# A change to a kernel

A Trainium2 kernel in Tile for eight cores. Each change is traced through the code before it is run; then its result is given, and at the end why.

## The inputs

From the reference program:

~~~python
D_MODEL = 1024
BATCH = 1
SEQ = 2048
DEPTH = 2
CHUNK = 64
PLE_DIM = 256
N_A = DEPTH // 2
N_B = DEPTH - N_A
POOL_WINDOWS = (2, 4, 8, 16)
N_POOL_GROUPS = len(POOL_WINDOWS)
POOL_GROUP_DIM = D_MODEL // N_POOL_GROUPS
POOL_WMAX = max(POOL_WINDOWS)
SB_HEADS = 16
SB_HEAD_DIM = D_MODEL // SB_HEADS
SB_SCALE = SB_HEAD_DIM ** -0.5
Q_BLOCK = 128
EPS = 1e-6
kernel_name = "yoco_pool_stickbreaking_hybrid"
_drawn_inputs = setup_float32
def setup_float32(seed: int = 0) -> dict:
    key = jax.random.key(0)
    ks = jax.random.split(key, 20)
    D, C = D_MODEL, POOL_GROUP_DIM
    f32 = jnp.float32
    def nrm(k, shape, fan_in, gain=1.0):
        return jax.random.normal(k, shape, f32) * (gain * fan_in ** -0.5)
    def gain(k, shape):
        return 1.0 + 0.05 * jax.random.normal(k, shape, f32)
    return {
        "x": jax.random.normal(ks[0], (BATCH, SEQ, D), f32),
        "p": jax.random.normal(ks[1], (DEPTH, BATCH, SEQ, PLE_DIM), f32),
        "a_norm": gain(ks[2], (N_A, D)),
        "a_w_in": nrm(ks[3], (N_A, D, 2 * D), D),
        "a_w_group": nrm(ks[4], (N_A, N_POOL_GROUPS, C, C), C),
        "a_scale": gain(ks[5], (N_A, D)),
        "a_w_out": nrm(ks[6], (N_A, D, D), D, 0.5),
        "kv_norm": gain(ks[7], (D,)),
        "w_kv": nrm(ks[8], (D, 2 * D), D),
        "k_norm": gain(ks[9], (SB_HEAD_DIM,)),
        "b_norm": gain(ks[10], (N_B, D)),
        "b_w_in": nrm(ks[11], (N_B, D, 2 * D), D),
        "b_q_norm": gain(ks[12], (N_B, SB_HEAD_DIM)),
        "b_w_out": nrm(ks[13], (N_B, D, D), D, 0.5),
        "ple_w": nrm(ks[14], (DEPTH, PLE_DIM, D), PLE_DIM, 0.5),
        "ple_gate_w": nrm(ks[15], (DEPTH, D, D), D),
    }
def setup_float32(seed=0):
    import zlib
    import numpy as np
    out = dict(_drawn_inputs(seed))
    spreads = {}
    factors = {'a_norm': 3.169,
     'a_scale': 4.426,
     'kv_norm': 6.002,
     'k_norm': 8.0,
     'b_norm': 5.954,
     'b_q_norm': 8.0}
    for name, (base, spread) in spreads.items():
        noise = np.random.default_rng([zlib.crc32(name.encode()), seed]).standard_normal(out[name].shape)
        drawn = base * np.exp(spread * noise) if base else spread * noise
        out[name] = __import__('jax').numpy.asarray(drawn.astype(out[name].dtype))
    for name, factor in factors.items():
        out[name] = (out[name] * factor).astype(out[name].dtype)
    return out
def setup_inputs():
    return {k: jnp.asarray(v).astype(jnp.bfloat16) for k, v in setup_float32(0).items()}
~~~

## The kernel

This version passes the check below.

~~~python
import numpy as np
import ml_dtypes
import concourse.bass as bass
import concourse.tile as tile
from concourse import mybir
from contextlib import ExitStack
F32 = mybir.dt.float32
BF16 = mybir.dt.bfloat16
F16 = mybir.dt.float16
I32 = mybir.dt.int32
ACT = mybir.ActivationFunctionType
ALU = mybir.AluOpType
AX = mybir.AxisListType
PSUM = bass.MemoryType.PSUM
D = 1024
KT = 8
EPS = 1e-6
NC = 8
GROUPS = [list(range(8))]
WINDOWS = (2, 4, 8, 16)
def input_shard_spec() -> dict[str, tuple]:
    return {}
SEG = 64
ORD = (0, 4, 1, 5, 2, 6, 3, 7)
def _band_tables():
    t = np.arange(128)[None, :]
    s = np.arange(128)[:, None]
    k = np.arange(16)[:, None]
    th = np.arange(16)[None, :]
    def one(first, segs):
        size = 128 // segs
        main = np.zeros((128, 4, 128), np.float32)
        halo = np.zeros((32, 4, segs, 16), np.float32)
        out = np.zeros((128, 640), np.float32)
        for g, w in enumerate(WINDOWS):
            cnt = np.minimum(t + 1, w) if first else np.full_like(t, w)
            main[:, g] = np.where((s <= t) & (s > t - w) & (s // size == t // size), 1.0 / cnt, 0.0) - (s == t)
            if not first:
                for x in range(segs):
                    lo = 16 * (x + 2 - segs)
                    halo[lo:lo + 16, g, x] = np.where(k - 16 > th - w, 1.0 / w, 0.0)
        out[:, 0:512] = main.reshape(128, 512)
        out[:32, 512:512 + 64 * segs] = halo.reshape(32, 64 * segs)
        return out
    return np.concatenate([one(c == 0, 1) for c in range(NC)] + [one(False, 2)], axis=0)
def _const_table():
    ident = np.eye(128, dtype=np.float32)
    flip = ident[::-1].copy()
    swap = np.roll(ident, SEG, axis=0)
    flip64 = flip @ swap
    p = np.arange(128)[:, None]
    c = np.arange(128)[None, :]
    mask = np.where(c <= p, -1e30, 0.0)
    step = np.where(p == c + 1, 1.0, 0.0) - ident
    ones = np.where(p == 0, 1.0, 0.0) + 0.0 * c
    edge = np.where((p == 0) & (c == 127), 1.0, 0.0)
    bf = np.concatenate([mask, swap @ mask, ident], axis=1).astype(ml_dtypes.bfloat16).view(np.uint16)
    hf = np.concatenate([ident, flip, flip64, swap, step, ones, edge, swap @ step, swap @ ones, swap @ edge],
                        axis=1).astype(np.float16).view(np.uint16)
    return np.concatenate([bf, hf], axis=1).view(ml_dtypes.bfloat16)
def kernel(tc: tile.TileContext, ins: dict, outs: list) -> None:
    nc = tc.nc
    out = outs[0]
    bands_d = nc.inline_tensor(_band_tables().astype(np.float16), name="bands")
    const_d = nc.inline_tensor(_const_table(), name="consts")
    pid = nc.sync.partition_id()
    outer, stage_a = ExitStack(), ExitStack()
    def pool(es, name, bufs, **kw):
        return es.enter_context(tc.tile_pool(name=name, bufs=bufs, **kw))
    cp = pool(outer, "const", 1)
    kp = pool(outer, "keep", 1)
    sp = pool(outer, "small", 2)
    b1p = pool(outer, "b1", 2)
    bk = pool(outer, "b1keep", 1)
    psB = pool(outer, "psB", 2, space=PSUM)
    wa = pool(stage_a, "wA", 1)
    aa = pool(stage_a, "actA", 1)
    psA = pool(stage_a, "psA", 3, space=PSUM)
    consts = cp.tile([128, 13 * 128], BF16, name="consts_sb")
    nc.scalar.dma_start(out=consts[:, 256:512], in_=const_d[:, 256:512])
    ident = consts[:, 256:384]
    masks = [consts[:, 128 * n:128 * n + 128] for n in range(2)]
    (ident16, flip16, flip64, swap16, step16, ones16, edge16, step16s, ones16s, edge16s) = [
        consts[:, 128 * n:128 * n + 128].bitcast(F16) for n in range(3, 13)]
    band_sb = [cp.tile([128, 640], F16, name=f"band{h}") for h in range(2)]
    grow = cp.tile([32, 128], BF16, name="grow")
    hrow = cp.tile([2, 128], BF16, name="hrow")
    for n, src in enumerate([ins["a_norm"][0, :], ins["a_scale"][0, :], ins["b_norm"][0, :], ins["kv_norm"][:]]):
        nc.scalar.dma_start(out=grow[8 * n:8 * n + 8, :], in_=src.rearrange("(kt p) -> kt p", p=128))
    x_sb = [aa.tile([128, D], BF16, name=f"x{h}") for h in range(2)]
    xh_sb = [aa.tile([128, D], BF16, name=f"xo{h}", tag=f"sg{h}") for h in range(2)]
    warm = cp.tile([128, 1], F32, name="warm")
    nc.vector.memset(warm[:], 0.0)
    nc.scalar.activation(warm[:], warm[:], ACT.Sigmoid)
    for h in range(2):
        for q in range(1, 4):
            nc.gpsimd.memset(xh_sb[h][32 * q:32 * q + 32, :], 0.0)
    def rows(dst, src, h):
        if h == 0:
            nc.sync.dma_start(out=dst[:, :], in_=src[bass.ds(pid * 128, 128), :])
        else:
            for x in range(2):
                nc.sync.dma_start(out=dst[64 * x:64 * x + 64, :], in_=src[bass.ds(pid * 64 + 1024 + 512 * x, 64), :])
    def load_x(h):
        rows(x_sb[h], ins["x"][0], h)
        if h == 0:
            prev = (pid + 15) % 16
            nc.sync.dma_start(out=xh_sb[h][0:32, :], in_=ins["x"][0, bass.ds(prev * 128 + 96, 32), :])
        else:
            for x in range(2):
                nc.sync.dma_start(out=xh_sb[h][16 * x:16 * x + 16, :],
                                  in_=ins["x"][0, bass.ds(pid * 64 + 1008 + 512 * x, 16), :])
    def load_w(p_, src, cols, name, splits=1, after=None):
        w = p_.tile([128, src.shape[0] // 128, cols], BF16, tag=name, name=name)
        v = src.rearrange("(kt p) n -> p kt n", p=128)
        step = cols // splits
        for s in range(splits):
            ld = nc.sync.dma_start(out=w[:, :, s * step:(s + 1) * step], in_=v[:, :, s * step:(s + 1) * step])
            if after is not None:
                tc.add_manual_dep(ld.ins, after.ins.name,
                                  mybir.DependencyInfo(mybir.DependencyClass.Sync, mybir.DependencyReason.DATA),
                                  reason="load behind the exchange")
        return w
    load_x(0)
    nc.sync.dma_start(out=band_sb[0][:], in_=bands_d[bass.ds(pid * 128, 128), :])
    w_in = wa.tile([128, KT, 2048], BF16, name="w_in")
    w_in_v = ins["a_w_in"][0].rearrange("(kt p) n -> p kt n", p=128)
    for s in range(4):
        nc.sync.dma_start(out=w_in[:, :, s * 512:(s + 1) * 512], in_=w_in_v[:, :, s * 512:(s + 1) * 512])
        if s == 0:
            load_x(1)
            nc.sync.dma_start(out=band_sb[1][:], in_=bands_d[1024:1152, :])
    w_grp = wa.tile([128, 4, 2, 256], BF16, name="w_grp")
    nc.sync.dma_start(out=w_grp[:], in_=ins["a_w_group"][0].rearrange("g (ct p) d -> p g ct d", p=128))
    w_out = load_w(wa, ins["a_w_out"][0], D, "w_out", 2)
    p_sb = []
    for h in range(2):
        pt = aa.tile([128, 256], BF16, name=f"p0{h}")
        rows(pt, ins["p"][0, 0], h)
        p_sb.append(pt)
    for n, src in enumerate([ins["k_norm"].rearrange("(o h p) -> o h p", o=1, h=1),
                             ins["b_q_norm"].rearrange("o (h p) -> o h p", h=1)]):
        nc.sync.dma_start(out=hrow[n:n + 1, :].rearrange("o (h p) -> o h p", h=2), in_=src.to_broadcast([1, 2, 64]))
    ple0 = load_w(wa, ins["ple_w"][0], D, "ple0")
    gate0 = load_w(wa, ins["ple_gate_w"][0], D, "gate0", 2)
    nc.sync.dma_start(out=consts[:, 512:], in_=const_d[:, 512:])
    nc.sync.dma_start(out=consts[:, 0:256], in_=const_d[:, 0:256])
    w4r = bk.tile([128, KT, 512], BF16, name="w4r", tag="kv")
    w4 = kp.tile([128, KT, 512], F16, name="w4")
    for n, (src, off) in enumerate([
        (ins["b_w_in"][0], 0), (ins["w_kv"], 0), (ins["w_kv"], 1024), (ins["b_w_in"][0], 1024),
    ]):
        v = src.rearrange("(kt p) n -> p kt n", p=128)
        nc.sync.dma_start(out=w4r[:, :, n * 128:(n + 1) * 128], in_=v[:, :, bass.ds(pid * 128 + off, 128)])
    ple1 = load_w(kp, ins["ple_w"][1], D, "ple1")
    p1_sb = []
    for h in range(2):
        pt = kp.tile([128, 256], BF16, name=f"p1{h}")
        rows(pt, ins["p"][1, 0], h)
        p1_sb.append(pt)
    zeros = cp.tile([128, 1], F32, name="zeros")
    nc.gpsimd.memset(zeros[:], 0.0)
    gps0 = psA.tile([128, 1024], BF16, tag="d0", name="gT")
    nc.tensor.transpose(gps0[:, 0:32], grow[:], ident[0:32, 0:32])
    gains = cp.tile([128, 32], F32, name="gains")
    nc.vector.tensor_copy(gains[:], gps0[:, 0:32])
    a_norm, a_scale = gains[:, 0:8], gains[:, 8:16]
    def rsqrt(ss, n, inv, tag):
        v = sp.tile([128, n], F32, name="rs_v", tag=f"{tag}v")
        nc.vector.tensor_scalar(v[:], ss, inv, EPS, op0=ALU.mult, op1=ALU.add)
        y = sp.tile([128, n], I32, name="rs_y", tag=f"{tag}y")
        nc.vector.tensor_scalar(y[:], v[:].bitcast(I32), -0.5, float(0x5F3759DF), op0=ALU.mult, op1=ALU.add)
        yf = y[:].bitcast(F32)
        t = sp.tile([128, n], F32, name="rs_t", tag=f"{tag}t")
        for _ in range(2):
            nc.vector.scalar_tensor_tensor(t[:], yf, -0.5, v[:], op0=ALU.mult, op1=ALU.mult)
            nc.vector.tensor_tensor(t[:], t[:], yf, op=ALU.mult)
            nc.vector.scalar_tensor_tensor(yf, t[:], 1.5, yf, op0=ALU.add, op1=ALU.mult)
        return yf
    def transposes(src, perm, dst_ps, n=KT):
        for kt in range(n):
            nc.tensor.transpose(dst_ps[:, kt * 128:(kt + 1) * 128], src[:, kt * 128:(kt + 1) * 128], perm)
    class Stream:
        def __init__(self, act, ps, sfx):
            self.act, self.ps, self.sfx = act, ps, sfx
            self.n = 0
        def sb(self, shape, dtype, tag, name=None):
            self.n += 1
            return self.act.tile(shape, dtype, tag=f"{tag}{self.sfx}", name=f"{name or tag}{self.sfx}_{self.n}")
        def d(self, dtype=F32):
            self.n += 1
            return self.ps.tile([128, 512 if dtype == F32 else 1024], dtype, tag=f"d{self.sfx}",
                                name=f"d{self.sfx}_{self.n}")
    def phase_a(h, S):
        stat = cp.tile([128, 2], F32, name=f"statA{h}")
        nc.vector.memset(stat[:], 1.0)
        junk = S.sb([128, D], BF16, "xab")
        junk2 = S.sb([128, D], BF16, "hn")
        nc.vector.tensor_tensor_reduce(junk[:], x_sb[h][:], x_sb[h][:], 1.0, 0.0, ALU.mult, ALU.add, stat[:, 0:1])
        nc.scalar.activation(junk2[0:32, :], xh_sb[h][0:32, :], ACT.Square, accum_out=stat[0:32, 1:2])
        rA = rsqrt(stat[:], 2, 1.0 / D, f"rA{h}")
        segs = 1 + h
        hw = 640 + 64 * segs
        bs = S.sb([128, 768], F16, "xs")
        nc.vector.tensor_scalar(bs[:, 0:512], band_sb[h][:, 0:512], rA[:, 0:1], None, op0=ALU.mult)
        nc.vector.tensor_scalar(bs[:, 640:hw], band_sb[h][:, 512:hw - 128], rA[:, 1:2], None, op0=ALU.mult)
        nc.vector.tensor_scalar(bs[:, 512:640], ident16, rA[:, 0:1], None, op0=ALU.mult)
        yield "stat"
        hpT = S.sb([128, KT, 512], F16, "hpT")
        for kt in range(KT):
            ps = S.d()
            nc.tensor.matmul(ps[:], lhsT=x_sb[h][:, kt * 128:(kt + 1) * 128], rhs=bs[:, 0:512],
                             start=True, stop=False, skip_group_check=True)
            nc.tensor.matmul(ps[:].rearrange("p (g t) -> p g t", g=4 * segs)[:, :, 0:16],
                             lhsT=xh_sb[h][:, kt * 128:(kt + 1) * 128],
                             rhs=bs[:, 640:hw].rearrange("p (g t) -> p g t", g=4 * segs),
                             start=False, stop=True, skip_group_check=True)
            if kt % 2:
                nc.scalar.activation(hpT[:, kt, :], ps[:], ACT.Copy, scale=a_norm[:, kt:kt + 1])
            else:
                nc.vector.tensor_scalar(hpT[:, kt, :], ps[:], a_norm[:, kt:kt + 1], None, op0=ALU.mult)
        yield "pool"
        hT = S.sb([128, KT, 128], F16, "hT")
        for q in range(2):
            tps = S.d()
            for kt in range(4 * q, 4 * q + 4):
                nc.tensor.matmul(tps[:, (kt % 4) * 128:(kt % 4) * 128 + 128], lhsT=x_sb[h][:, kt * 128:(kt + 1) * 128],
                                 rhs=bs[:, 512:640], start=True, stop=True)
            nc.vector.tensor_tensor(hT[:, 4 * q:4 * q + 4, :], tps[:].rearrange("p (a b) -> p a b", a=4),
                                    a_norm[:, 4 * q:4 * q + 4].unsqueeze(2).to_broadcast([128, 4, 128]), op=ALU.mult)
        yield "h"
        pooT = S.sb([128, KT, 128], F16, "pooT")
        for half in range(2):
            ps = S.d()
            for c in range(4):
                ct = half * 4 + c
                for kt in range(KT):
                    nc.tensor.matmul(ps[:, c * 128:(c + 1) * 128], lhsT=w_in[:, kt, ct * 128:(ct + 1) * 128],
                                     rhs=hpT[:, kt, (ct // 2) * 128:(ct // 2 + 1) * 128],
                                     start=kt == 0, stop=kt == KT - 1)
            nc.scalar.copy(pooT[:, half * 4:half * 4 + 4, :].rearrange("p a b -> p (a b)"), ps[:])
            yield f"u{half}"
        zs = S.sb([128, KT, 128], F16, "zs")
        for half in range(2):
            ps = S.d()
            for c in range(4):
                ct = half * 4 + c
                for kt in range(KT):
                    nc.tensor.matmul(ps[:, c * 128:(c + 1) * 128],
                                     lhsT=w_in[:, kt, 1024 + ct * 128:1024 + (ct + 1) * 128],
                                     rhs=hT[:, kt, :], start=kt == 0, stop=kt == KT - 1)
            zsl = zs[:, half * 4:half * 4 + 4, :]
            nc.scalar.activation(zsl.rearrange("p a b -> p (a b)"), ps[:], ACT.Sigmoid)
            for c in range(4):
                ct = half * 4 + c
                nc.vector.scalar_tensor_tensor(zs[:, ct, :], ps[:, c * 128:(c + 1) * 128],
                                               a_scale[:, ct:ct + 1], zs[:, ct, :], op0=ALU.mult, op1=ALU.mult)
            yield f"z{half}"
        yT = S.sb([128, KT, 128], F16, "hT")
        for half in range(2):
            ps = S.d()
            for c in range(4):
                dt_ = half * 4 + c
                g, dd = dt_ // 2, dt_ % 2
                for ct in range(2):
                    nc.tensor.matmul(ps[:, c * 128:(c + 1) * 128], lhsT=w_grp[:, g, ct, dd * 128:(dd + 1) * 128],
                                     rhs=pooT[:, 2 * g + ct, :], start=ct == 0, stop=ct == 1)
            nc.vector.tensor_tensor(yT[:, half * 4:half * 4 + 4, :].rearrange("p a b -> p (a b)"), ps[:],
                                    zs[:, half * 4:half * 4 + 4, :].rearrange("p a b -> p (a b)"), op=ALU.mult)
        yield "g"
        xa = S.sb([128, D], F32, "xa")
        xab = S.sb([128, D], BF16, "xab")
        for n in range(2):
            sl = slice(n * 512, (n + 1) * 512)
            ps = S.d()
            for kt in range(KT):
                nc.tensor.matmul(ps[:], lhsT=yT[:, kt, :], rhs=w_out[:, kt, sl], start=kt == 0, stop=kt == KT - 1)
            nc.vector.tensor_tensor(xa[:, sl], ps[:], x_sb[h][:, sl], op=ALU.add)
            nc.scalar.copy(xab[:, sl], xa[:, sl])
            yield f"o{n}"
        pps = S.d(BF16)
        transposes(p_sb[h], ident, pps, 2)
        pT = S.sb([128, 2, 128], BF16, "pT")
        nc.scalar.copy(pT[:].rearrange("p a b -> p (a b)"), pps[:, 0:256])
        tps = S.d(BF16)
        transposes(xab, ident, tps)
        xaT = S.sb([128, KT, 128], BF16, "pooT")
        flat = xaT[:].rearrange("p a b -> p (a b)")
        nc.vector.tensor_copy(flat[:, 0:512], tps[:, 0:512])
        nc.scalar.copy(flat[:, 512:1024], tps[:, 512:1024])
        yield "t"
        x1 = x1s[h] = kp.tile([128, D], F32, name=f"x1{h}")
        st = sp.tile([128, 2], F32, name=f"st{h}", tag=f"st{h}")
        junk = S.sb([128, D], BF16, "xab")
        for n in range(2):
            sl = slice(n * 512, (n + 1) * 512)
            gps = S.d()
            for kt in range(KT):
                nc.tensor.matmul(gps[:], lhsT=xaT[:, kt, :], rhs=gate0[:, kt, sl], start=kt == 0, stop=kt == KT - 1)
            sg = S.sb([128, 512], F32, "sg")
            nc.scalar.activation(sg[:], gps[:], ACT.Sigmoid)
            lps = S.d()
            for kt in range(2):
                nc.tensor.matmul(lps[:], lhsT=pT[:, kt, :], rhs=ple0[:, kt, sl], start=kt == 0, stop=kt == 1)
            nc.vector.tensor_tensor(sg[:], lps[:], sg[:], op=ALU.mult)
            nc.vector.tensor_tensor(x1[:, sl], xa[:, sl], sg[:], op=ALU.add)
            nc.scalar.activation(junk[:, sl], x1[:, sl], ACT.Square, accum_out=st[:, n:n + 1])
            yield f"G{n}"
        nc.vector.tensor_tensor(st[:, 0:1], st[:, 0:1], st[:, 1:2], op=ALU.add)
        r1 = rsqrt(st[:, 0:1], 1, 1.0 / D, f"r1{h}")
        yield "r"
        xn = S.sb([128, D], F16, "hn")
        tps = S.d(F16)
        xs = xss[h] = kp.tile([128, D], F16, name=f"xs{h}")
        for n in range(2):
            nc.vector.tensor_scalar(xn[:, n * 512:(n + 1) * 512], x1[:, n * 512:(n + 1) * 512], r1[:, 0:1], None,
                                    op0=ALU.mult)
        yield "n"
        for n in range(2):
            sl = slice(n * 512, (n + 1) * 512)
            transposes(xn[:, sl], flip16, tps[:, sl], 4)
            (nc.scalar.copy, nc.vector.tensor_copy)[n](xs[:, sl], tps[:, sl])
        yield "x"
    def exchange(dst, src, pattern, kind):
        with tc.collective(replica_groups=GROUPS, shared_outs=[dst], sems=1) as cc:
            (recv,) = cc.sems
            inc = cc.remote_dma_broadcast_einops(dst, src, remote_sem=recv, **{kind: pattern})
            cc.wait_inc(recv, inc, acquire=[dst], expected_ns=6500)
    for n in range(4):
        for kt in range(KT):
            gi = 16 if n in (0, 3) else 24
            nc.gpsimd.tensor_scalar(w4[:, kt, n * 128:(n + 1) * 128], w4r[:, kt, n * 128:(n + 1) * 128],
                                    gains[:, gi + kt:gi + kt + 1], 1.0, op0=ALU.mult, op1=ALU.mult)
    kvz = bk.tile([128, 3, 16, 128], F16, name="kv", tag="kv")
    kT, vv, zz = kvz[:, 0], kvz[:, 1], kvz[:, 2]
    qp = bk.tile([128, 16, 2, 128], F16, name="qp")
    qkn = [bk.tile([128, 2, 3, 128], F16, name=f"qkn{n}") for n in range(2)]
    for n in range(2):
        nc.gpsimd.memset(qkn[n][:], 0.0)
    xall = [kp.tile([128, 8, D], F16, name="xall0", tag="xall0"), None]
    x1s, xss = [None, None], [None, None]
    def rsqrt_ops(eng, ss, n, inv, tag):
        v = sp.tile([128, n], F32, name="rs_v", tag=f"{tag}v")
        y = sp.tile([128, n], I32, name="rs_y", tag=f"{tag}y")
        t = sp.tile([128, n], F32, name="rs_t", tag=f"{tag}t")
        yf = y[:].bitcast(F32)
        ops = [
            lambda: eng.tensor_scalar(v[:], ss, inv, EPS, op0=ALU.mult, op1=ALU.add),
            lambda: eng.tensor_scalar(y[:], v[:].bitcast(I32), -0.5, float(0x5F3759DF), op0=ALU.mult, op1=ALU.add),
        ]
        if eng is nc.gpsimd:
            ops.append(lambda: eng.tensor_scalar(v[:], v[:], -0.5, None, op0=ALU.mult))
        for _ in range(2):
            if eng is nc.gpsimd:
                ops += [
                    lambda: eng.tensor_tensor(t[:], yf, yf, op=ALU.mult),
                    lambda: eng.tensor_tensor(t[:], t[:], v[:], op=ALU.mult),
                    lambda: eng.tensor_scalar(t[:], t[:], 1.5, None, op0=ALU.add),
                    lambda: eng.tensor_tensor(yf, t[:], yf, op=ALU.mult),
                ]
            else:
                ops += [
                    lambda: eng.scalar_tensor_tensor(t[:], yf, -0.5, v[:], op0=ALU.mult, op1=ALU.mult),
                    lambda: eng.tensor_tensor(t[:], t[:], yf, op=ALU.mult),
                    lambda: eng.scalar_tensor_tensor(yf, t[:], 1.5, yf, op0=ALU.add, op1=ALU.mult),
                ]
        return ops, yf
    class B1:
        def __init__(self, g):
            self.g = g
            self.raw = b1p.tile([128, 2, 256], F32, name=f"raw{g}", tag="raw")
            self.sq = b1p.tile([128, 2, 256], F32, name=f"sq{g}", tag="sq", bufs=1)
            self.ps, self.sgz = [None, None], [None, None]
        def mm(self, a, part):
            i = 2 * self.g + a
            if part == 0:
                self.ps[a] = psB.tile([128, 512], F32, tag="d", name=f"b{self.g}{a}")
            for kt in range(4 * part, 4 * part + 4):
                if i < 8:
                    lhsT = xall[0][:, i, kt * 128:(kt + 1) * 128]
                else:
                    lhsT = self.rows[a][:, kt * 128:(kt + 1) * 128]
                self.last = nc.tensor.matmul(self.ps[a][:], lhsT=lhsT,
                                             rhs=w4[:, kt, :], start=kt == 0, stop=kt == KT - 1)
        def pack(self, a):
            i = 2 * self.g + a
            r, c = 2 * (i % 4), 64 if i < 12 else 0
            self.rows = getattr(self, "rows", {})
            self.rows[a] = pa.tile([128, D], F16, name=f"rows{i}", tag="rows", bufs=2)
            nc.gpsimd.tensor_copy(self.rows[a][:].rearrange("p (k r c) -> p k r c", k=KT, r=2),
                                  xall[1][:, r:r + 2, :].rearrange("p r (k c) -> p k r c", k=KT)[:, :, :, c:c + 64])
        def evac(self, a, eng):
            ps, slot = self.ps[a], 15 - 2 * self.g - a
            nc.scalar.copy(self.raw[:, a, :], ps[:, 0:256])
            if eng is nc.vector:
                nc.scalar.activation(self.sq[:, a, :], ps[:, 0:256], ACT.Square)
            nc.scalar.copy(kvz[:, 1:3, slot, :], ps[:, 256:512].rearrange("p (b c) -> p b c", b=2))
            self.sgz[a] = b1p.tile([128, 128], F32, name=f"sgz{self.g}{a}", tag="sgz")
            nc.scalar.activation(self.sgz[a][:], ps[:, 384:512], ACT.Sigmoid)
        def spread(self, a, eng):
            slot, raw = 15 - 2 * self.g - a, self.raw[:, a, :]
            if eng is not nc.vector:
                eng.tensor_tensor(self.sq[:, a, :], raw, raw, op=ALU.mult)
            (nc.gpsimd if self.g > 2 else eng).tensor_tensor(zz[:, slot, :], zz[:, slot, :], self.sgz[a][:], op=ALU.mult)
        def chain(self, eng):
            ssum = sp.tile([128, 8], F32, name=f"ssum{self.g}", tag="ssum")
            ops, rr = rsqrt_ops(eng, ssum[:], 8, 1.0 / 64, "rq")
            self.rr = rr.rearrange("p (a g) -> p a g", a=2)
            return [lambda: nc.vector.tensor_reduce(ssum[:], self.sq[:].rearrange("p a (g d) -> p (a g) d", d=64),
                                                    axis=AX.X, op=ALU.add)] + ops
        def norm(self, eng):
            qk = qkn[self.g % 2]
            for a in range(2):
                flat = qk[:, a].rearrange("p b c -> p (b c)")
                eng.tensor_tensor(
                    flat.rearrange("p (g d) -> p g d", d=64)[:, 0:4:3, :],
                    self.raw[:, a, 0:128].rearrange("p (g d) -> p g d", d=64),
                    self.rr[:, a, 0:2].unsqueeze(2).to_broadcast([128, 2, 64]), op=ALU.mult)
                eng.tensor_tensor(
                    qk[:, a, 2, :].rearrange("p (g d) -> p g d", d=64),
                    self.raw[:, a, 128:256].rearrange("p (g d) -> p g d", d=64),
                    self.rr[:, a, 2:4].unsqueeze(2).to_broadcast([128, 2, 64]), op=ALU.mult)
        def transpose(self):
            self.tps = psB.tile([128, 1024], F16, tag="d", name=f"bt{self.g}")
            for a in range(2):
                for w in range(3):
                    nc.tensor.transpose(self.tps[:, (a * 4 + w) * 128:(a * 4 + w + 1) * 128],
                                        qkn[self.g % 2][:, a, w, :], swap16 if w == 2 and self.g > 3 else ident16)
        def diff(self):
            self.dps = psT.tile([128, 512], F32, tag="t", name=f"dv{self.g}")
            for a in range(2):
                slot, o = 15 - 2 * self.g - a, self.dps[:, (1 - a) * 128:(2 - a) * 128]
                nc.tensor.matmul(o, lhsT=step16 if slot > 7 else step16s, rhs=vv[:, slot, :], start=a == 0, stop=slot == 15,
                                 skip_group_check=True)
                if slot < 15:
                    nc.tensor.matmul(o, lhsT=edge16 if slot > 6 else edge16s, rhs=vv[:, slot + 1, :], start=False, stop=True,
                                     skip_group_check=True)
        def keep_diff(self):
            lo = 14 - 2 * self.g
            nc.scalar.copy(dv[:, lo:lo + 2, :].rearrange("p a b -> p (a b)"), self.dps[:, 0:256])
        def place(self):
            t4 = self.tps[:].rearrange("p (a w t) -> p a w t", a=2, w=4)
            for a in range(2):
                slot = 15 - 2 * self.g - a
                nc.scalar.copy(qp[:, slot], t4[:, a, 0:2, :])
                self.placed = nc.scalar.activation(kT[:, slot, :], t4[:, a, 2, :], ACT.Copy, scale=gqk[:])
        def project_now(self):
            for a in range(2):
                self.mm(a, 0)
                self.mm(a, 1)
                self.evac(a, nc.vector)
                self.spread(a, nc.vector)
            self.finish_now(False)
        def finish_now(self, spread=True):
            if spread:
                for a in range(2):
                    self.spread(a, nc.vector)
            for op in self.chain(nc.vector):
                op()
            self.norm(nc.vector)
    S0, S1 = Stream(aa, psA, "0"), Stream(aa, psA, "1")
    hg = cp.tile([128, 2], F32, name="hg")
    gqk = cp.tile([128, 1], F32, name="gqk")
    streams = [phase_a(0, S0), phase_a(1, S1)]
    def run(h, names):
        for name in names.split():
            got = next(streams[h])
            assert got == name, (got, name)
    run(0, "stat pool h u0 u1 z0 z1 g o0 o1 t G0 G1 r n x")
    hps = psB.tile([128, 1024], BF16, tag="d", name="hT_")
    nc.tensor.transpose(hps[:, 0:2], hrow[:], ident[0:2, 0:2])
    nc.vector.tensor_copy(hg[:], hps[:, 0:2])
    nc.vector.tensor_tensor(gqk[:], hg[:, 0:1], hg[:, 1:2], op=ALU.mult)
    exchange(xall[0][:], xss[0][:], "R p f -> S p R f", "repeat")
    run(1, "stat pool h u0 u1 z0 z1 g o0 o1 t G0 G1")
    b1s = [B1(0)]
    b1s[0].project_now()
    with tc.issue_after(b1s[0].last.ins):
        run(1, "r n x")
    xs1 = xss[1]
    stage_a.close()
    rt = dict(reuse_waits="tile")
    bp = pool(outer, "B", 1, **rt)
    pP = pool(outer, "attP", 5, **rt)
    pa = pool(outer, "att", 4, **rt)
    pk = pool(outer, "keeps", 7, **rt)
    fp = pool(outer, "fin", 1, **rt)
    psT = pool(outer, "psT", 2, space=PSUM, **rt)
    psO = pool(outer, "psO", 2, space=PSUM, **rt)
    psL = pool(outer, "psL", 2, space=PSUM, **rt)
    xall[1] = bp.tile([128, 8, D], F16, name="xall1", tag="xall1")
    exchange(xall[1][:], xs1[:], "R p f -> S p R f", "repeat")
    dv = bp.tile([128, 16, 128], F16, name="dv")
    ysends = [bp.tile([128, 8, n], F16, name=f"ys{h}") for h, n in enumerate((128, 64, 64))]
    yrecvs = [bp.tile([128, 8, n], F16, name=f"yr{h}") for h, n in enumerate((128, 64, 64))]
    x1hl = [kp.tile([128, D], BF16, name=f"x1hl{n}", tag=f"xs{n}") for n in range(2)]
    class Final:
        def __init__(self, h):
            self.h = h
            self.pl = fp.tile([128, D], F32, name=f"pl{h}", tag=f"pl{h}")
            self.xb = fp.tile([128, D], F32, name=f"xb{h}", tag="xb")
            self.xab = fp.tile([128, D], BF16, name=f"xab{h}", tag="xab")
            self.xaT = fp.tile([128, KT, 128], BF16, name=f"xaT{h}", tag="xaT")
            self.pT = fp.tile([128, 256], BF16, name=f"pT{h}", tag="pT")
            self.res = [fp.tile([128, 512], BF16, name=f"res{h}{n}", tag=f"res{n}") for n in range(2)]
            self.ps = {}
        def embed(self):
            tps = psT.tile([128, 1024], BF16, tag="t", name="pt")
            transposes(p1_sb[self.h], ident, tps, 2)
            nc.scalar.copy(self.pT[:], tps[:, 0:256])
        def ple(self, n):
            ps = psB.tile([128, 512], F32, tag="d", name=f"ple{self.h}{n}")
            for kt in range(2):
                nc.tensor.matmul(ps[:], lhsT=self.pT[:, kt * 128:(kt + 1) * 128], rhs=ple1[:, kt, n * 512:(n + 1) * 512],
                                 start=kt == 0, stop=kt == 1)
            nc.scalar.copy(self.pl[:, n * 512:(n + 1) * 512], ps[:])
        def mm(self, what, n, k0, k1):
            if k0 == 0:
                self.ps[what, n] = psB.tile([128, 512], F32, tag="d", name=f"{what}{self.h}{n}")
            ps = self.ps[what, n]
            for kt in range(k0, k1):
                if what == "bo":
                    lhsT, rhs = yrecvs[self.h][:, kt, :], b_out
                else:
                    lhsT, rhs = self.xaT[:, kt, :], gate1
                nc.tensor.matmul(ps[:], lhsT=lhsT, rhs=rhs[:, kt, n * 512:(n + 1) * 512],
                                 start=kt == 0, stop=kt == KT - 1)
        def resid(self, n):
            sl = slice(n * 512, (n + 1) * 512)
            nc.vector.tensor_tensor(self.xb[:, sl], self.ps["bo", n][:], x1s[self.h][:, sl], op=ALU.add)
            nc.gpsimd.tensor_copy(self.xab[:, sl], self.xb[:, sl])
        def turn(self, n):
            tps = psT.tile([128, 1024], BF16, tag="t", name="xt")
            transposes(self.xab[:, n * 512:(n + 1) * 512], ident, tps, 4)
            nc.scalar.copy(self.xaT[:, 4 * n:4 * n + 4, :].rearrange("p a b -> p (a b)"), tps[:, 0:512])
        def close(self, n):
            sl = slice(n * 512, (n + 1) * 512)
            eng = nc.gpsimd
            sg = fp.tile([128, 512], F32, name=f"sg{self.h}{n}", tag=f"sg{n}")
            nc.scalar.activation(sg[:], self.ps["gt", n][:], ACT.Sigmoid)
            eng.tensor_tensor(sg[:], self.pl[:, sl], sg[:], op=ALU.mult)
            eng.tensor_tensor(self.res[n][:], self.xb[:, sl], sg[:], op=ALU.add)
        def gather(self):
            h = self.h
            every = kp.tile([128, 2, 8, 512], BF16, name=f"every{h}", tag="xall0")
            ev = [every[:, n] for n in range(2)]
            with tc.collective(replica_groups=GROUPS, shared_outs=[every[:]], sems=2) as cc:
                incs = [cc.remote_dma_broadcast_einops(ev[n], self.res[n][:], remote_sem=cc.sems[n],
                                                       repeat="R p f -> S p R f") for n in range(2)]
                for n in range(2):
                    cc.wait_inc(cc.sems[n], incs[n], acquire=[ev[n]], expected_ns=4000)
            for n in range(2):
                nc.sync.dma_start(out=out[0, h * 1024:(h + 1) * 1024, n * 512:(n + 1) * 512]
                                  .rearrange("(r p) f -> p r f", p=128), in_=ev[n])
    class FinalT:
        def __init__(self, x):
            self.x = x
            self.pl = fp.tile([128, 512], F32, name=f"plT{x}", tag="plT")
            self.xaT = fp.tile([128, D], BF16, name=f"xaTT{x}", tag="xab")[:, 0:512].rearrange("p (a b) -> p a b", a=8)
            self.sg = fp.tile([128, 512], F32, name=f"sgT{x}", tag="sg0")
            self.resT = fp.tile([128, KT, 128], BF16, name=f"resT{x}", tag="xaT")[:, 0:4, :].rearrange(
                "p a (b c) -> p (a b) c", b=2)
            self.rs = fp.tile([128, 2, 256], BF16, name=f"rs{x}", tag="rs")
        def group(self, ps, q, lhs, rhs, start, stop):
            c = ORD[q] * 128
            for n, (w, r) in enumerate(zip(lhs, rhs)):
                nc.tensor.matmul(ps[:, q * 64:q * 64 + 64], lhsT=w[:, c:c + 128], rhs=r, start=start and n == 0,
                                 stop=stop and n == len(lhs) - 1, skip_group_check=True)
        def pre_ple(self):
            ps = psB.tile([128, 512], F32, tag="d", name=f"plT{self.x}_")
            lo = 64 * self.x
            for q in range(8):
                self.group(ps, q, [ple1[:, kt, :] for kt in range(2)],
                           [pT1[:, kt * 128 + lo:kt * 128 + lo + 64] for kt in range(2)], q == 0, True)
            nc.scalar.copy(self.pl[:], ps[:])
        def pre_x(self):
            self.xps = psB.tile([128, 512], F32, tag="d", name=f"xps{self.x}")
            sel = ident[:, 64 * self.x:64 * self.x + 64]
            for q in range(8):
                self.group(self.xps, q, [w[:] for w in x1hl], [sel, sel], q == 0, False)
        def bout(self, q0, q1):
            yr = yrecvs[1 + self.x]
            for q in range(q0, q1):
                self.group(self.xps, q, [b_out[:, kt, :] for kt in range(KT)], [yr[:, kt, :] for kt in range(KT)],
                           False, True)
        def xT(self, half, copy):
            copy(self.xaT[:, 4 * half:4 * half + 4, :].rearrange("p a b -> p (a b)"),
                 self.xps[:, 256 * half:256 * half + 256])
        def gt(self, q0, q1, k0, k1):
            if q0 == 0 and k0 == 0:
                self.gps = psB.tile([128, 512], F32, tag="d", name=f"gps{self.x}")
            for q in range(q0, q1):
                self.group(self.gps, q, [gate1[:, ORD[k], :] for k in range(k0, k1)],
                           [self.xaT[:, k, :] for k in range(k0, k1)], q == 0 and k0 == 0, k1 == KT)
        def sig(self, half):
            sl = slice(256 * half, 256 * half + 256)
            nc.scalar.activation(self.sg[:, sl], self.gps[:, sl], ACT.Sigmoid)
        def close(self, half, eng):
            sl = slice(256 * half, 256 * half + 256)
            eng.tensor_tensor(self.sg[:, sl], self.pl[:, sl], self.sg[:, sl], op=ALU.mult)
            nc.vector.tensor_tensor(self.resT[:, 4 * half:4 * half + 4, :].rearrange("p a b -> p (a b)"),
                                    self.xps[:, sl], self.sg[:, sl], op=ALU.add)
        def outT(self, half):
            tps = psT.tile([128, 1024], BF16, tag="t", name="ot")
            for m in range(2):
                q = 4 * half + 2 * m
                nc.tensor.transpose(tps[:, m * 128:m * 128 + 128],
                                    self.resT[:, q:q + 2, :].rearrange("p a b -> p (a b)"), ident)
            nc.scalar.copy(self.rs[:, half, :], tps[:, 0:256])
        def gather(self):
            base = 1024 + 512 * self.x
            every = kp.tile([128, 2, 8, 256], BF16, name=f"everyT{self.x}", tag="xall0")
            with tc.collective(replica_groups=GROUPS, shared_outs=[every[:]], sems=2) as cc:
                incs = [cc.remote_dma_broadcast_einops(every[:, n], self.rs[:, n, :], remote_sem=cc.sems[n],
                                                       repeat="R p f -> S p R f") for n in range(2)]
                for n in range(2):
                    cc.wait_inc(cc.sems[n], incs[n], acquire=[every[:, n]], expected_ns=2500)
            for n in range(2):
                for nh in range(2):
                    c = nh * 512 + n * 256
                    (nc.sync, (nc.sync, nc.scalar)[self.x])[nh].dma_start(
                        out=out[0, base:base + 512, c:c + 256].rearrange("(r p) f -> p r f", p=64),
                        in_=every[64 * nh:64 * nh + 64, n])
    def split(n, most):
        k = -(-n // most)
        return [n // k + (1 if x < n % k else 0) for x in range(k)]
    class Tile16:
        def __init__(self, i):
            self.i, self.slot, self.nblk = i, 15 - i, i + 1
            self.P, self.ops = [None, None], None
            self.aT = {}
        def logits(self, hd, b0, nb):
            if b0 == 0:
                self.P[hd] = pP.tile([128, 2048], F16, name=f"P{self.i}{hd}", tag="P")
            w, sl = nb * 128, self.slot + b0
            l = psL.tile([128, 512], F32, tag="l", name="l")
            nc.tensor.matmul(l[:, 0:w], lhsT=qp[:, self.slot, hd, :],
                             rhs=kT[:, sl:sl + nb, :].rearrange("p a b -> p (a b)"),
                             start=True, stop=b0 > 0, skip_group_check=True)
            if b0 == 0:
                nc.tensor.matmul(l[:, 0:128], lhsT=ident, rhs=masks[self.i // 8], start=False, stop=True, skip_group_check=True)
            keep = pk.tile([128, 512], F32, tag="keep", name="keep")
            nc.scalar.activation(keep[:, 0:w], l[:, 0:w], ACT.Sigmoid, scale=-0.125)
            return keep
        def scan(self, hd, b0, nb, l):
            w, p0, P = nb * 128, b0 * 128, self.P[hd]
            nc.vector.tensor_tensor_scan(P[:, p0:p0 + w], l[:, 0:w], zeros[:].to_broadcast([128, w]),
                                         1.0 if b0 == 0 else P[:, p0 - 1:p0], op0=ALU.mult, op1=ALU.add)
        def flip(self, hd, done, n):
            tps = psT.tile([128, 1024], F16, tag="t", name="t")
            P, c0 = self.P[hd], done * 128
            for b in range(n):
                nc.tensor.transpose(tps[:, b * 128:(b + 1) * 128], P[:, c0 + b * 128:c0 + (b + 1) * 128], ident16)
            aT = pa.tile([128, 1024], F16, name=f"aT{self.i}{hd}{done}", tag="aT")
            nc.scalar.copy(aT[:, 0:n * 128], tps[:, 0:n * 128])
            self.aT[hd, done] = aT
        def pv(self, hd, done, n):
            if self.ops is None:
                self.ops = psO.tile([128, 128], F32, tag="o", name=f"o{self.i}")[:]
                nc.tensor.matmul(self.ops, lhsT=ones16 if self.i < 8 else ones16s, rhs=vv[:, self.slot, :], start=True, stop=False,
                                 skip_group_check=True)
            aT = self.aT[hd, done]
            for b in range(n):
                nc.tensor.matmul(self.ops[:, hd * 64:hd * 64 + 64], lhsT=aT[:, b * 128:(b + 1) * 128],
                                 rhs=dv[:, self.slot + done + b, hd * 64:hd * 64 + 64],
                                 start=False, stop=done + b == self.nblk - 1, skip_group_check=True)
        def gate(self):
            self.yrow = pa.tile([128, 128], F16, name=f"yrow{self.i}", tag="yrow")
            nc.vector.tensor_tensor(self.yrow[:], self.ops, zz[:, self.slot, :], op=ALU.mult)
        def turn(self):
            self.ty = psT.tile([128, 1024], F16, tag="t", name="ty")
            nc.tensor.transpose(self.ty[:, 0:128], self.yrow[:], flip16 if self.i < 8 else flip64)
        def send(self):
            if self.i < 8:
                nc.scalar.copy(ysends[0][:, self.i, :], self.ty[:, 0:128])
            else:
                r = 2 * (self.i % 4)
                nc.scalar.copy(ysends[self.i // 4 - 1][:, r:r + 2, :].rearrange("p a b -> p (a b)"), self.ty[:, 0:128])
    pieces, start_of = [], {}
    for i in range(16):
        start_of[i] = len(pieces)
        tile_i, parts, done, b0 = Tile16(i), split(i + 1, 4), 0, 0
        for x, nb in enumerate(parts):
            b0 += nb
            end = (done, b0 - done) if x % 2 or x == len(parts) - 1 or i == 15 else None
            for hd in range(2):
                pieces.append((tile_i, hd, b0 - nb, nb, end))
            done = b0 if end else done
    N = len(pieces)
    at = {}
    def later(k, fn, *args):
        at.setdefault(k, []).append((fn, args))
    def place_b1(g, steps, chain0, per, t_step):
        box, eng = [], nc.vector if g < 5 else nc.gpsimd
        def start():
            box.append(B1(g))
            b1s.append(box[0])
        def quarter(x):
            box[0].mm(x // 2, x % 2)
        early = steps[0] - (5 if g > 3 else 0)
        later(early, start)
        if g > 3:
            later(early, lambda: box[0].pack(0))
            later(early + 2, lambda: box[0].pack(1))
        for x, k in enumerate(steps):
            later(k, quarter, x)
            if x % 2:
                later(k + 1, lambda a: box[0].evac(a, eng), x // 2)
                later(k + 2, lambda a: box[0].spread(a, eng), x // 2)
        ops = []
        def chain_step(first):
            if first:
                ops.extend(box[0].chain(eng))
            for _ in range(per if eng is nc.vector else 9):
                if ops:
                    ops.pop(0)()
        k = chain0
        for x in range(0, 9, per if eng is nc.vector else 5):
            later(k, chain_step, x == 0)
            k += 1
        later(k, lambda: box[0].norm(nc.gpsimd))
        later(t_step, lambda: box[0].transpose())
        later(t_step, lambda: box[0].diff())
        later(t_step + 1, lambda: box[0].place())
        later(t_step, lambda: box[0].keep_diff())
    for g in range(1, 3):
        b1s.append(B1(g))
        b1s[g].project_now()
        b1s[g - 1].transpose()
        b1s[g - 1].place()
        b1s[g - 1].diff()
        b1s[g - 1].keep_diff()
    b_out = load_w(bp, ins["b_w_out"][0], D, "b_out", after=b1s[1].placed)
    gate1 = load_w(bp, ins["ple_gate_w"][1], D, "gate1", after=b1s[1].placed)
    later(3, lambda: b1s[2].transpose())
    later(3, lambda: b1s[2].diff())
    later(4, lambda: b1s[2].place())
    later(3, lambda: b1s[2].keep_diff())
    place_b1(3, [0, 1, 2, 4], 6, 3, 11)
    place_b1(4, [5, 6, 7, 8], 11, 2, 18)
    place_b1(5, [10, 12, 14, 16], 20, 1, 28)
    place_b1(6, [20, 22, 24, 26], 31, 1, 38)
    place_b1(7, [29, 31, 33, 35], 44, 1, 54)
    def split_x1():
        nc.gpsimd.tensor_copy(x1hl[0][:], x1s[1][:])
        nc.gpsimd.tensor_tensor(x1hl[1][:], x1s[1][:], x1hl[0][:], op=ALU.subtract)
    def embed():
        tps = psT.tile([128, 1024], BF16, tag="t", name="pt")
        transposes(p1_sb[1], ident, tps, 2)
        nc.scalar.copy(pT1[:], tps[:, 0:256])
    def turn_y(x):
        exchange(yrecvs[x][:], ysends[x][:], "R p S f -> S p R f", "rearrange")
    pT1 = bp.tile([128, 256], BF16, name="pT1")
    later(3, split_x1)
    later(33, embed)
    later(start_of[8] + 9, turn_y, 0)
    later(start_of[12] + 6, turn_y, 1)
    later(N + 5, turn_y, 2)
    fin0 = Final(0)
    k = 36
    for fn in [lambda: fin0.embed(), lambda: fin0.ple(0), lambda: fin0.ple(1)]:
        later(k, fn)
        k += 1
    for n in range(2):
        for q in range(4):
            later(k, fin0.mm, "bo", n, 2 * q, 2 * q + 2)
            k += 1
        later(k + 3, fin0.resid, n)
    for n in range(2):
        later(k + 4, fin0.turn, n)
        k += 1
    for n in range(2):
        for q in range(4):
            later(k + 3, fin0.mm, "gt", n, 2 * q, 2 * q + 2)
            k += 1
        later(k + 3, fin0.close, n)
    later(k + 4, fin0.gather)
    f = FinalT(0)
    k += 1
    later(k, f.pre_ple)
    later(k + 1, f.pre_x)
    for x in range(4):
        later(k + 2 + x, f.bout, 2 * x, 2 * x + 2)
    later(k + 4, f.xT, 0, nc.scalar.copy)
    later(k + 6, f.xT, 1, nc.scalar.copy)
    for x in range(4):
        later(k + 7 + x, f.gt, 2 * x, 2 * x + 2, 0, 8)
    later(k + 12, f.sig, 0)
    later(k + 13, f.sig, 1)
    later(k + 16, f.close, 0, nc.vector)
    later(k + 16, f.close, 1, nc.vector)
    later(k + 17, f.outT, 0)
    later(k + 17, f.outT, 1)
    later(k + 17, f.gather)
    last = FinalT(1)
    later(N + 1, last.pre_ple)
    later(N + 2, last.pre_x)
    k = N + 5
    later(k, last.bout, 0, 8)
    later(k, last.xT, 0, nc.scalar.copy)
    later(k, last.xT, 1, nc.vector.tensor_copy)
    later(k, last.gt, 0, 8, 0, 4)
    later(k, last.gt, 0, 4, 4, 8)
    later(k, last.sig, 0)
    later(k, last.close, 0, nc.vector)
    later(k, last.gt, 4, 8, 4, 8)
    later(k, last.sig, 1)
    later(k, last.outT, 0)
    later(k, last.close, 1, nc.vector)
    later(k, last.outT, 1)
    later(k, last.gather)
    with tc.manual_schedule(engines={mybir.EngineType.PE, mybir.EngineType.Activation, mybir.EngineType.DVE,
                                     mybir.EngineType.Pool}):
        ls = {}
        ahead = 0
        for k in range(-2, N + 12):
            while ahead < min(N, k + 3 + min(4, max(0, k // 8))):
                t, hd, b0, nb, _ = pieces[ahead]
                ls[ahead] = t.logits(hd, b0, nb)
                ahead += 1
            if 0 <= k < N:
                t, hd, b0, nb, end = pieces[k]
                t.scan(hd, b0, nb, ls.pop(k))
                if end is not None:
                    later(k + 1, t.flip, hd, *end)
                    later(k + 3, t.pv, hd, *end)
                    if hd == 1 and sum(end) == t.nblk:
                        g = k + {7: 7, 11: 5, 14: 6, 15: 4}.get(t.i, (5, 7, 9, 9)[t.i // 4])
                        later(g, t.gate)
                        later(g + 1, t.turn)
                        later(g + 1, t.send)
            for fn, args in at.pop(k, []):
                fn(*args)
        assert not at, at
    outer.close()
~~~

## The check

Each version is built for the chip and then run in the instruction-level simulator with its race detector on. The run must end, and the outputs must be finite and agree with the reference within bounds. A version can fail by a data race, a semaphore race, a deadlock, NaN or inf, wrong values, a read of memory that it has not written, or a refusal by the build. The simulator fills memory that was never written with NaN and refuses most reads of bytes that still belong to an earlier tile. Tile gives a tile its slot at its first write; tiles of one tag take their slots in the order in which the code first writes them, while other ready work may be reordered; a deadlock over slots is found when the kernel is built.

## Change 1, to the kernel above

~~~diff
--- before.py
+++ after.py
@@ -754,7 +754,7 @@
     later(3, split_x1)
     later(33, embed)
     later(start_of[8] + 9, turn_y, 0)
-    later(start_of[12] + 6, turn_y, 1)
+    later(start_of[12] + 4, turn_y, 1)
     later(N + 5, turn_y, 2)
     fin0 = Final(0)
     k = 36
~~~

### Trace

1. The diff has one hunk with one line. `later(start_of[12] + 6, turn_y, 1)` becomes `later(start_of[12] + 4, turn_y, 1)`. It moves the trace position of `exchange(yrecvs[1][:], ysends[1][:], "R p S f -> S p R f", "rearrange")`. Buffers touched: `ysends[1]` as source and `yrecvs[1]` as destination, both [128, 8, 64] F16 (1024 bytes a partition), plus the one collective semaphore `recv`. Shapes, tags and PSUM banks do not change.

2. The step numbers come from `pieces`. `split(i + 1, 4)` gives 1 part for i = 0..3, 2 for 4..7, 3 for 8..11 and 4 for 12..15, and each part yields two pieces (hd 0 and 1). Tiles 0..3 take 8 pieces, 4..7 take 16, 8..11 take 24 and 12..15 take 32. So `start_of[8]` = 24, `start_of[12]` = 48 and N = 80. The exchange moves from step 54 to step 52.

3. Which tiles fill `ysends[1]`? `send` uses `ysends[self.i // 4 - 1][:, r:r + 2, :]` with `r = 2 * (self.i % 4)`. Tiles 8, 9, 10 and 11 write slots 0:2, 2:4, 4:6 and 6:8. No memset or other instruction writes this tile.

4. When is each send placed? The loop sets `g = k + {7: 7, 11: 5, 14: 6, 15: 4}.get(t.i, (5, 7, 9, 9)[t.i // 4])` at the tile's last hd = 1 piece, then queues `send` at g + 1.
   - Tile 8: pieces 24..29, g = 29 + 9 = 38, send at 39.
   - Tile 9: last piece 35, g = 44, send at 45.
   - Tile 10: last piece 41, g = 50, send at 51.
   - Tile 11: pieces 42..47, g = 47 + 5 = 52, gate at 52, turn and send at 53.

5. Does the exchange at step 52 still follow tile 11's send? Within a step, `at.pop(k, [])` runs functions in append order. `turn_y` was appended during setup, and tile 11's `gate` only when the loop reached k = 47, so at step 52 the exchange is traced even before that gate. The send comes one step later, at 53. With the old value 54 it came after the send; now it precedes it.

6. Could dependency tracking hold the exchange until the later write? Dependencies come from access history as instructions are traced. At step 52 the recorded writers of `ysends[1]` are the ScalarE copies of tiles 8, 9 and 10. The copy of tile 11 is traced afterwards, so it is a write after the exchange's read and must wait for that read. No scheduling can turn the order round, and `tc.manual_schedule` covers the Activation engine as well.

7. What does the exchange read? The source is the whole `ysends[1][:]`. Slots 6:8 are columns 384..511, bytes 768..1023 on all 128 partitions. The tile already has its slot, taken at tile 8's send, but these bytes were not written under its name.

8. Is their old content NaN or earlier data? `bp` opens after `stage_a.close()` with `reuse_waits="tile"`, so its space may be former `wA` or `actA` space, such as `w_in`. The exact address is not printed. In that space the bytes still belong to an earlier tile and the read is refused; in fresh space they are unwritten. Both are reads of bytes this tile never wrote.

9. Remaining places. `yrecvs[1]` is read by `f.bout`: running the counter gives k = 58 at `later(k, f.pre_ple)`, so bout stands at 60..63, after the exchange at 52. `turn_y(0)` stays at 33, after tile 7's send at 30 + 1 = 31. `turn_y(2)` stays at 85; tile 15 ends at piece 79 with g = 83, so its send is at 84. These stay ordered, and semaphore counts and transfer sizes do not change.

10. The order of steps 4 to 6 is fixed on every schedule: the exchange reads slots 6 and 7 before tile 11 fills them. The write is ordered behind the read, so a race does not come first. NaN or wrong output would need the read to be let through. The forecast is a failing read of bytes not written for this tile.

Verdict before the run: it reads memory that it has not written, or goes out of bounds (chance of passing: 2 in 100).

### Result

The version read memory that it had not written, or went out of bounds.

~~~text
concourse.bass_interp.WorkerFailure: Worker process crashed during simulation: 1 (exit code 1), 3 (exit code 1)
Worker 1 raised RuntimeError: Attempt to read data for sbuf tensor ys1_1008 (id: 100) accessed memory that's potentially conflicting with
- w_in_149 (line 126, id: 16)
(The other workers' errors are in this exception's `raised`, and on stderr.)
~~~

## Trying a fix

Steps 4 to 8 found this fault: worker 1's `ys1_1008` (id 100) is `ysends[1]`, whose slots 6:8 still belong to `w_in_149` (line 126, id 16). Tile 11's send must precede step 52; offset 3 puts it at 51. Steps 31 and 84 already precede exchanges 33 and 85.

~~~diff
--- before.py
+++ after.py
@@ -826,5 +826,5 @@
                     later(k + 3, t.pv, hd, *end)
                     if hd == 1 and sum(end) == t.nblk:
-                        g = k + {7: 7, 11: 5, 14: 6, 15: 4}.get(t.i, (5, 7, 9, 9)[t.i // 4])
+                        g = k + {7: 7, 11: 3, 14: 6, 15: 4}.get(t.i, (5, 7, 9, 9)[t.i // 4])
                         later(g, t.gate)
                         later(g + 1, t.turn)
~~~

Tile 11's gate lands at 47 + 3 = 50, behind its last `pv`, which is queued for step 50 just before it. `send` at 51 then fills slots 6:8 before the exchange at 52. Tile 10 is gated and sent in the same two steps, but four `yrow` slots and immediately copied `ty` tiles leave room. The tighter order on the PE, Activation and DVE queues adds only backward dependencies, so a pass is likely. Chance of passing: 91 in 100.

The patched version passed the check.

The patch cures the fault: tile 11's `send` is now traced at 51, and the exchange stays at 52, so the change is kept whole. The pass bears out that order, and no slot deadlock appeared; the patched version was not run on a chip. Given up are two steps of slack for tile 11: its `gate` now follows the last `pv` within step 50 instead of two steps later.

## Why change 1 failed

Dependencies follow trace order, and `at.pop` runs each step's list in append order, so a read is held only behind writes already traced. The rule comes from the language and from the scheduling loop. Before the change, tile 11's `send` at 53 preceded the exchange at 54.

A chip would be harmed: by the pattern slot S goes to core S, so cores 6 and 7 would get stale bytes in `yrecvs[1]`, which `bout` reads (not run).

The trace in hindsight. The forecast of the trace was right, and by the real cause. Steps 4 and 5 decided it, with step 6 showing that tracking orders the write behind the read. Step 8 rested on an unprinted address and left two cases open; the message settles it as an earlier tile's bytes. The pass of the patched version agrees with the recount of the sends and of the `pv` queued ahead of the `gate`.

To carry over. When a call in a step table such as `later` is moved, compute the step of the last writer of every slot that the call reads, and where the steps are equal check the append order. Here the whole of `ysends[1]` is sent, so the last tile's `send` sets the earliest legal step.
